# A change to a kernel

A Trainium2 kernel in raw Bass. Each change is traced through the code before it is run; then its result is given, and at the end why.

## The inputs

From the reference program:

~~~python
D_MODEL = 2048
BATCH = 1
SEQ = 256
DEPTH = 1
CHUNK = 64
N_MIXERS = 3
HEAD_DIM = 64
ROPE_THETA = 10000.0
MAX_START_FRAME = 4096
RMS_EPS = 1e-6
SUBLN_EPS = 1e-5
MASK_VALUE = -1e30
SWA_WINDOW = 128
SWA_WINDOW_CHUNKS = SWA_WINDOW // CHUNK
SWA_Q_HEADS = D_MODEL // HEAD_DIM
SWA_KV_HEADS = 8
SWA_GROUP = SWA_Q_HEADS // SWA_KV_HEADS
DIFF_HEADS = D_MODEL // (2 * HEAD_DIM)
DIFF_Q_BLOCK = 128
RWKV_HEAD = 64
RWKV_HEADS = D_MODEL // RWKV_HEAD
RWKV_DECAY_LORA = 96
RWKV_AAA_LORA = 96
RWKV_GATE_LORA = 256
RWKV_LNX_EPS = 64e-5
FFN_HIDDEN = ((8 * D_MODEL // 3 + 255) // 256) * 256
N_SWA_LAYERS = (DEPTH + N_MIXERS - 1) // N_MIXERS
N_DIFF_LAYERS = (DEPTH + N_MIXERS - 2) // N_MIXERS
N_RWKV_LAYERS = DEPTH // N_MIXERS
kernel_name = "hybrid_swa_diff_rwkv7_adaln_sandwich"
~~~

The reference program's inputs, by name, type and shape:

~~~text
x: float32 [1, 256, 2048]
c: float32 [1, 2048]
positions: int32 [1, 256]
mod_w: float32 [1, 2048, 12288]
mod_b: float32 [1, 12288]
norm_g: float32 [1, 4, 2048]
ffn_w_in: float32 [1, 2048, 11264]
ffn_w_out: float32 [1, 5632, 2048]
swa_w_qkv: float32 [1, 2048, 3072]
swa_w_o: float32 [1, 2048, 2048]
swa_sinks: float32 [1, 32]
diff_w_qkv: float32 [0, 2048, 6144]
diff_w_o: float32 [0, 2048, 2048]
diff_lambda: float32 [0, 4, 64]
diff_subln_g: float32 [0, 128]
rwkv_mu: float32 [0, 6, 2048]
rwkv_w_rkv: float32 [0, 3, 2048, 2048]
rwkv_w_o: float32 [0, 2048, 2048]
rwkv_w0: float32 [0, 2048]
rwkv_w1: float32 [0, 2048, 96]
rwkv_w2: float32 [0, 96, 2048]
rwkv_a0: float32 [0, 2048]
rwkv_a1: float32 [0, 2048, 96]
rwkv_a2: float32 [0, 96, 2048]
rwkv_g1: float32 [0, 2048, 256]
rwkv_g2: float32 [0, 256, 2048]
rwkv_k_k: float32 [0, 2048]
rwkv_k_a: float32 [0, 2048]
rwkv_r_k: float32 [0, 32, 64]
rwkv_lnx_g: float32 [0, 2048]
rwkv_lnx_b: float32 [0, 2048]
~~~

## The kernel

This version passes the check below. Parts that the changes do not touch are left out, as marked.

~~~python
from contextlib import ExitStack
import concourse.bass as bass
from concourse import mybir
P = 128
F32 = mybir.dt.float32
F32R = mybir.dt.float32r
I32 = mybir.dt.int32
ACT = mybir.ActivationFunctionType
ALU = mybir.AluOpType
AX = mybir.AxisListType
D = 2048
T = 256
HB = T // P
KT = D // P
N = 512
NB = D // N
HD = 64
HALF = HD // 2
CHUNK = 64
QH = D // HD
KVH = 8
KVW = KVH * HD
# ... lines 23 to 27 left out
WP = 4
# ... lines 29 to 38 left out
PI_IN = 3.1415925
TWO_PI = (6.28125, 0.0019350051879882812, 3.0199188e-07)
ROUND = 12582912.0
def after(q, s, n=1):
    return q + (s + n) // 4, (s + n) % 4
def build(nc, x, crow, cT, mod_h, pos, invf, mod_w, modbT, gT, w_qkv, w_o, sinks, w_in, w_out, out):
    with ExitStack() as ctx:
        def sb(name, shape, dt=F32):
            return ctx.enter_context(nc.sbuf_tensor(name, shape, dt))
        def sem(name):
            return ctx.enter_context(nc.semaphore(name))
# ... lines 50 to 54 left out
        hThi = sb("hThi", [P, KT, T], F32R)
        hTlo = sb("hTlo", [P, KT, T], F32R)
# ... lines 57 to 63 left out
        ropeC = sb("ropeC", [P, HB, HD])
        ropeS = sb("ropeS", [P, HB, HD])
        sinkp = sb("sinkp", [P, 2 * QH])
        sinkn = sb("sinkn", [P, 2 * QH])
# ... lines 68 to 77 left out
        def at(name, kb, shape, dt=F32):
            return nc.alloc_sbuf_tensor_at(name, shape, dt, offset=base + int(kb * 1024))
        x0 = at("x0", 32, [P, HB, D])
# ... lines 81 to 87 stand in the diff
        graw = [at(f"graw{s}", 8 * s, [P, GP * N])[:, :] for s in range(GRING)]
# ... lines 89 to 94 stand in the diff
        gacc2 = at("gacc2", 44, [P, 2, N])
        qT = at("qT", 48, [P, 4, 4, CHUNK])
        kT = at("kT", 52, [P, 4, T])
        vr = at("vr", 56, [P, HB, KVW])
        vS = at("vS", 60, [P, KVW])
        pS = at("pS", 62, [P, 2, 2, 4, P])
# ... lines 101 to 113 left out
        ps = ctx.enter_context(nc.psum_tensor("ps", [P, 8, N], F32))
# ... lines 115 to 118 left out
        hi_done, lo_half, lo_done = sem("hi_done"), sem("lo_half"), sem("lo_done")
        pe_done = sem("pe_done")
# ... lines 121 to 124 left out
        cz_zero, g_step, g_evac, reduced, mod_added = (
            sem(n) for n in ("cz_zero", "g_step", "g_evac", "reduced", "mod_added"))
        cb_in, g_in, gain_in, cb_pe = sem("cb_in"), sem("g_in"), sem("gain_in"), sem("cb_pe")
        c_in, k_in, x_in, x1_in = sem("c_in"), sem("k_in"), sem("x_in"), sem("x1_in")
        consts = sem("consts")
        id_zero, id_done = sem("id_zero"), sem("id_done")
        silu_c = sem("silu_c")
        setup = sem("setup")
        sines = sem("sines")
        tables = sem("tables")
# ... lines 135 to 140 stand in the diff
        sc_pe, rmax, m_ready, es_sum, es_done = (
            sem(n) for n in ("sc_pe", "rmax", "m_ready", "es_sum", "es_done"))
        p_exp, den_sum, r_ready, p_act = (
            sem(n) for n in ("p_exp", "den_sum", "r_ready", "p_act"))
        pt_pe, pt_act = sem("pt_pe"), sem("pt_act")
# ... lines 146 to 171 left out
        def _(sp):
            def load_w(q, s, src, first=False):
                if not first:
                    for done in (hi_done, lo_done):
                        sp.wait_ge(done, 4 * q + s - 3)
                sp.dma_start(raw[:, s], src).then_inc(w_loaded[s], 16)
# ... lines 178 to 182 left out
            def load_m(n, j):
# ... lines 184 to 186 left out
                src = mod_w[bass.ds(4 * (n - 4 if isinstance(n, int) and n < 8 else n - 8) + f, 1), :,
                            half * MHALF:(half + 1) * MHALF]
                sp.dma_start(mraw[:, j % 4], src.rearrange("a p k -> p (a k)")).then_inc(m_loaded[j % 4], 16)
            def block_src(w, r, col):
                return w[bass.ds(col, 1), r].rearrange("a p t n -> p (a t) n")
# ... lines 192 to 198 stand in the diff
                elif g < 40:
                    n, k = WO_ORDER[g - 24]
                    src = block_src(w_o, k, n)
                else:
                    src = block_src(w_in, g - 40, 0)
                load_w(g // 4, g % 4, src)
            def load_mods(m, count):
                for k in range(m, m + count):
                    load_m(vector_of(k), k % MPN)
# ... lines 208 to 210 left out
            load_first_w(0)
            load_first_w(1)
            for c in range(3):
                load_g(c + 1, 0)
# ... lines 215 to 286 stand in the diff
            load_w(10, 3, block_src(w_in, 3, 0))
            def f1_ahead(i, with_mod):
# ... lines 289 to 313 left out
        def _(act):
            A = nc.scalar.activation
            def hi(q, s):
                act.wait_ge(w_loaded[s], 16 * (q + 1))
                g = 4 * q + s
                if not isinstance(g, int):
                    act.wait_ge(pe_done, g - 1)
                elif g >= SRING:
                    act.wait_ge(pe_done, PE_FREES.get(g, g - 1))
                A(split_of(q, s)[0], raw[:, s], ACT.Copy).then_inc(hi_done, 1)
# ... lines 324 to 342 left out
            def sums_out(n):
                act.wait_ge(g_step, GP * (n + 1))
                if n >= 2:
                    act.wait_ge(reduced, n - 1)
                sums = gacc if n < 4 else gacc2
                A(sums[:, n % 2], ps[:, 6 + n % 2], ACT.Copy).then_inc(g_evac, 1)
            for b in range(HB):
                for r in range(4):
                    act.wait_ge(xt, 4 * b + r + 1)
                    A(nT[:, 4 * r:4 * r + 4, b * P:(b + 1) * P],
                      ps[:, X_BANKS[4 * b + r]].rearrange("p (k t) -> p k t", t=P), ACT.Copy).then_inc(nT_done, 1)
            def half_ready(sig, count, q, b):
                if b == 0:
# ... lines 356 to 384 stand in the diff
                act.wait_ge(m_ready, 2 * i + x + 1)
                for u in range(2):
# ... lines 387 to 393 left out
            def normalise(i, x):
                act.wait_ge(r_ready, 2 * i + x + 1)
                for u in range(2):
                    for t in range(4):
                        s = pS[:, x, u, t, 0:keys_of(x, t)]
                        p = A(s, s, ACT.Copy, scale=den[:, x, u, t:t + 1])
                    p.then_inc(p_act, 1)
            def pT_out(i):
                for x in range(2):
                    for u in range(2):
                        act.wait_ge(pt_pe, 4 * i + 2 * x + u + 1)
                        A(pT[:, x, u], ps[:, 2 + 2 * x + u], ACT.Copy).then_inc(pt_act, 1)
# ... lines 406 to 412 stand in the diff
                    act.wait_ge(qk_pe, 2 * i + e + 3)
                    A(qT[:, :, 2 * e:2 * e + 2].rearrange("p c m q -> p m c q"),
                      ps[:, 2 + e].rearrange("p (m c q) -> p m c q", m=2, c=4), ACT.Copy).then_inc(qT_done, 1)
            def oT_out(i):
                for x in range(2):
                    act.wait_ge(pv_pe, 2 * i + x + 1)
                    A(oThi[:, 4 * i:4 * i + 4, x * P:(x + 1) * P],
                      ps[:, 4 + x].rearrange("p (a t) -> p a t", t=P), ACT.Copy).then_inc(oThi_done, 1)
            def hi_of(g):
# ... lines 422 to 482 stand in the diff
            pT_out(3)
            oT_out(3)
            hi_of(31)
            def grow_evac(rnd, b0, n0):
                for e in range(2):
                    act.wait_ge(diag_pe, n0 + 2 * rnd + e + 1)
                    A(grow[:, bass.ds((2 * rnd + e) * N, N)], ps[:, b0 + e],
# ... lines 490 to 499 stand in the diff
            square_y(1)
            grow_evac(1, 6, 0)
            hi_of(37)
            hi_of(38)
            copy_y(2, 2)
# ... lines 505 to 511 stand in the diff
                    cs = slice(e * N, (e + 1) * N)
                    act.wait_ge(x1_done, 4 * b + e + 1)
                    A(y[:, b, cs], x1[:, b, cs], ACT.Square, accum_out=ssq[:, b, e:e + 1]).then_inc(x1sq, 1)
# ... lines 515 to 594 left out
            for n in range(HB * NB):
                act.wait_ge(y2_bank, n + 1)
                A(guT[:, 2 * n:2 * n + 2].rearrange("p k t -> p (k t)"), ps[:, n], ACT.Square,
                  accum_out=ssq[:, n // NB, n % NB:n % NB + 1]).then_inc(y2sq, 1)
            act.wait_ge(y2rs, 2)
            act.wait_ge(y2_gated, 8)
            A(gated(1, 3), gated(1, 3), ACT.Copy, scale=rstd[:, 5:6]).then_inc(y2_scaled, 1)
# ... lines 602 to 611 stand in the diff
                f, half = piece_of(j)
                done = done_of(n)
                dst = modT[:, bass.ds(4 * n + f, 1)]
                dve.wait_ge(m_loaded[j % 4], 16 * (done // 4 + j // 4 + 1))
# ... lines 616 to 620 left out
            count = [0]
            def link(ins):
                count[0] += 1
                ins.then_inc(setup, 1)
                dve.wait_ge(setup, count[0])
# ... lines 626 to 628 left out
            def lo_of(g):
                lo(g // 4, g % 4)
            def mods(m, count):
                for k in range(m, m + count):
                    mod(vector_of(k), k % MPN)
# ... lines 634 to 638 left out
            def modulate(c):
# ... lines 640 to 647 left out
                for k in range(4 * c, 4 * c + 4):
                    ins = V.tensor_scalar(nT[:, k], nT[:, k], acol[:, k:k + 1], modT[:, k:k + 1],
                                          ALU.mult, ALU.add)
                ins.then_inc(hf_done, 1)
            def h_lo(c):
# ... lines 653 to 664 stand in the diff
                                    ropeS[:, :, a:a + HALF].unsqueeze(2).broadcast_to([P, HB, 8, HALF]),
                                    ALU.mult).then_inc(rope_b, 1)
                yield
                dve.wait_ge(rope_a, n + 1)
# ... lines 669 to 720 stand in the diff
                    s = ps[:, 2:4].rearrange("p u (y w k) -> p u y w k", y=2, w=2)
                    V.tensor_reduce(mx[:, 0, :, 0:2], s[:, :, 0, :, 0:CHUNK], AX.X, ALU.max).then_inc(rmax, 1)
# ... lines 723 to 735 left out
            def denominator(i, u):
                dve.wait_ge(p_exp, 2 * i + u + 1)
                dve.wait_ge(es_done, 2 * i + u + 1)
                V.tensor_tensor(den[:, u], den[:, u], esink[:, u], ALU.add).then_inc(den_sum, 1)
                dve.wait_ge(den_sum, 2 * i + u + 1)
                V.reciprocal(den[:, u], den[:, u]).then_inc(r_ready, 1)
            def oT_lo(i):
                for x in range(2):
                    dve.wait_ge(oThi_done, 2 * i + x + 1)
                    hi4 = oThi[:, 4 * i:4 * i + 4, x * P:(x + 1) * P]
                    V.tensor_tensor(oTlo[:, 4 * i:4 * i + 4, x * P:(x + 1) * P],
# ... lines 747 to 842 stand in the diff
                                grow[:, cols].unsqueeze(1).broadcast_to([P, HB, cols.stop - cols.start]),
                                ALU.mult).then_inc(z_done, 1)
            def z_last(b):
                dve.wait_ge(ysq, 7 + b)
                V.tensor_tensor(y[:, b, 3 * N:], ps[:, b], grow[:, 3 * N:], ALU.mult).then_inc(z_done, 1)
# ... lines 848 to 882 left out
            def h2_lo(n):
                b, r = n // 4, n % 4
                dve.wait_ge(hhi2, n + 1)
                V.tensor_tensor(hTlo[:, 4 * r:4 * r + 4, b * P:(b + 1) * P],
                                hf[:, n % 2].rearrange("p (k t) -> p k t", t=P),
                                hThi[:, 4 * r:4 * r + 4, b * P:(b + 1) * P].bitcast(F32),
# ... lines 889 to 895 stand in the diff
            dve.wait_ge(ysq, 6)
            gate(slice(2 * N, 3 * N), 4)
            V.tensor_reduce(stat[:, 12:14], ssq[:, :, 0:3], AX.X, ALU.add).then_inc(ychain, 1)
            dve.wait_ge(ychain, 1)
            V.tensor_scalar(stat[:, 4:6], stat[:, 12:14], 1.0 / D, RMS_EPS, ALU.mult, ALU.add).then_inc(ychain, 1)
# ... lines 901 to 1077 left out
        def _(pe):
            mm = nc.tensor.matmul
            def split_ready(q, s, part):
                if part == 0:
                    pe.wait_ge(hi_done, 4 * q + s + 1)
                    pe.wait_ge(lo_half, 4 * q + s + 1)
                else:
                    pe.wait_ge(lo_done, 4 * q + s + 1)
            def three(dst, hi, lo, q, s, n, start, stop):
                high, low = split_of(q, s)
                mm(dst, hi, high[:, n], start=start, stop=False)
                mm(dst, hi, low[:, n], start=False, stop=False)
                return mm(dst, lo, high[:, n], start=False, stop=stop)
# ... lines 1091 to 1105 left out
            def turn(dst, src):
                return nc.tensor.transpose(dst, src, ident[:, :])
            def sums(n, js):
                for j in js:
                    p = GP * n + j
# ... lines 1111 to 1126 stand in the diff
                              start=True, stop=True)
                last.then_inc(reduced, 1)
# ... lines 1129 to 1136 stand in the diff
                last.then_inc(g_step, 1)
            pe.wait_ge(consts, 1)
            pe.wait_ge(cb_in, 16)
            for e in range(NB):
                mm(ps[:, e], ones[0:1, :], cb[0:1, e * N:(e + 1) * N], start=True, stop=True).then_inc(cb_pe, 1)
# ... lines 1142 to 1145 left out
            for b in range(HB):
                pe.wait_ge(xn, b + 1)
                for r in range(4):
                    if 4 * b + r >= 6:
                        pe.wait_ge(nT_done, 4 * b + r - 5)
                    for t in range(4):
                        last = turn(ps[:, X_BANKS[4 * b + r], t * P:(t + 1) * P], x0[:, b, (4 * r + t) * P:(4 * r + t + 1) * P])
# ... lines 1153 to 1170 stand in the diff
                        pe.wait_ge(p_act, 4 * i + 2 * x + u + 1)
                        for t in range(4):
                            last = turn(ps[:, 2 + 2 * x + u, t * P:(t + 1) * P], pS[:, x, u, t])
# ... lines 1174 to 1183 stand in the diff
            def q_turn(i):
# ... lines 1185 to 1190 stand in the diff
                                    qr[:, b, pr * P:(pr + 1) * P])
                    if pr % 2:
                        last.then_inc(qk_pe, 1)
# ... lines 1194 to 1200 stand in the diff
                    for y2 in range(2):
                        c = 2 * x + y2
                        keys = slice(max(c - 1, 0) * CHUNK, (c + 1) * CHUNK)
                        for w in range(2):
                            for u in range(2):
                                rows = slice(u * HD, (u + 1) * HD)
                                t = 2 * y2 + w
                                last = mm(ps[:, 2 + 2 * x + u, t * P:t * P + keys.stop - keys.start],
# ... lines 1209 to 1211 left out
            def outputs(i):
# ... lines 1213 to 1215 left out
                for x in range(2):
                    for y2 in range(2):
                        c = 2 * x + y2
                        for u in range(2):
                            cols = slice((2 * i + u) * HD, (2 * i + u + 1) * HD)
                            o = ps[u * HD:(u + 1) * HD, 4 + x].rearrange("p (m t) -> p m t", m=4)
                            v = (vr[0:CHUNK, 0, cols], vr[:, 0, cols], vS[:, cols], vr[:, 1, cols])[c]
                            rows = slice(0, CHUNK if c == 0 else P)
                            last = mm(o[:, :, y2 * CHUNK:(y2 + 1) * CHUNK], v,
# ... lines 1225 to 1299 stand in the diff
            scores(3)
            o_block(26, (1,))
            o_block(27)
# ... lines 1303 to 1327 left out
            def norm_turn(b):
                for r in range(4):
# ... lines 1330 to 1333 left out
                    bank = H2_BANKS[4 * b + r]
                    if b == 1 and bank in H2_BANKS[0:4]:
                        pe.wait_ge(hf2, H2_BANKS.index(bank) + 1)
                    for t in range(4):
                        k = 4 * r + t
# ... lines 1339 to 1345 stand in the diff
                    pe.wait_ge(gu_done, 2 * (i - 1) + b + 1)
                    for t in range(4):
                        last = turn(ps[:, 6 + b, t * P:(t + 1) * P], gu[:, b, t * P:(t + 1) * P])
                    last.then_inc(gu_pe, 1)
# ... lines 1350 to 1415 left out
SETUP_ANGLES = 17
# ... lines 1417 to 1420 left out
X_BANKS = (0, 1, 2, 3, 4, 5, 0, 1)
# ... lines 1422 to 1442 left out
    w_qkv = np.array(inputs["swa_w_qkv"])
# ... lines 1444 to 1472 left out
~~~

## The check

Each version is built for the chip and then run in the instruction-level simulator with its race detector on. The run must end, and the outputs must be finite and agree with the reference within bounds. A version can fail by a data race, a semaphore race, a deadlock, NaN or inf, wrong values, a read of memory that it has not written, or a refusal by the build. The simulator fills memory that was never written with NaN and refuses most reads of bytes that still belong to an earlier tile.

## Change 1, to the kernel above

~~~diff
--- before.py
+++ after.py
@@ -81,7 +81,7 @@
         nT = at("nT", 48, [P, KT, T])
         posi = at("posi", 72, [P, HB], I32)
         posf = at("posf", 73, [P, HB])
-        freq = at("freq", 74, [P, HALF])
+        freq = at("freq", 73.5, [P, HALF])
         ccol = at("ccol", 64, [P, KT])
         ccz = at("ccz", 78, [P, KT, 32])
         gacc = at("gacc", 67, [P, 2, N])
@@ -89,6 +89,8 @@
         oThi = at("oThi", 0, [P, KT, T], F32R)
         oTlo = at("oTlo", 16, [P, KT, T], F32R)
         qs = at("qs", 32, [P, HB, N])
+        qs0 = at("qs0", 70, [P, HB, N])
+        q1a, q1b, q1c = (at(f"q1{e}", kb, [P, HB, N]) for e, kb in (("a", 74), ("b", 32), ("c", 36)))
         qr = at("qr", 36, [P, HB, N])
         rtmp = at("rtmp", 40, [P, HB, N])
         kr = at("kr", 44, [P, HB, KVW])
@@ -135,6 +137,7 @@
         xsq, xms, xrs, xn, xt, nT_done = (sem(n) for n in ("xsq", "xms", "xrs", "xn", "xt", "nT_done"))
         a1, hf_done, hhi_done, h_ready = (sem(n) for n in ("a1", "hf_done", "hhi_done", "h_ready"))
         half_done, half_evac = sem("half_done"), sem("half_evac")
+        q1_pe, q1_evac, q1_add, q1_sum = sem("q1_pe"), sem("q1_evac"), sem("q1_add"), sem("q1_sum")
         rope_a, rope_b, rope_c = sem("rope_a"), sem("rope_b"), sem("rope_c")
         zeros, v_shift = sem("zeros"), sem("v_shift")
         qk_pe, qT_done, kT_done = sem("qk_pe"), sem("qT_done"), sem("kT_done")
@@ -192,7 +195,7 @@
             sp.dma_start(ccol[:, :], cT).then_inc(c_in, 16)
             sp.dma_start(cb[0:1, :], crow).then_inc(cb_in, 16)
             def load_first_w(g):
-                load_w(g // 4, g % 4, block_src(w_qkv, g // 3, (NB, NB + 1, 0)[g % 3]), first=g < 4)
+                load_w(g // 4, g % 4, block_src(w_qkv, g // 4, (NB, 0, NB + 1, 1)[g % 4]), first=g < 4)
             def load_block(g):
                 if g < 24:
                     src = block_src(w_qkv, g % 4, g // 4 - 2)
@@ -215,72 +218,65 @@
                 load_mods(8 * c + 8, 2)
                 load_g(c + 1, 1)
                 load_mods(8 * c + 10, 2)
-                load_first_w(3 * c + 2)
+                load_first_w(4 * c + 2)
                 load_g(c + 1, 2)
-                load_mods(8 * c + 12, 2)
+                load_first_w(4 * c + 3)
                 load_g(c + 1, 3)
-                load_mods(8 * c + 14, 2)
-                load_first_w(3 * c + 3)
-                load_first_w(3 * c + 4)
-            load_first_w(11)
-            load_mods(32, 1)
-            load_block(12)
-            load_mods(33, 3)
-            load_block(13)
-            load_block(14)
-            load_mods(36, 2)
-            load_block(15)
+                load_mods(8 * c + 12, 4)
+                load_first_w(4 * c + 4)
+                load_first_w(4 * c + 5)
+            load_first_w(14)
+            load_first_w(15)
+            load_mods(32, 2)
             load_block(16)
-            load_mods(38, 1)
+            load_mods(34, 1)
             load_block(17)
-            load_mods(39, 1)
+            load_mods(35, 2)
             load_block(18)
-            load_mods(40, 1)
             load_block(19)
-            load_mods(41, 2)
+            load_mods(37, 1)
             load_block(20)
-            load_mods(43, 1)
             load_block(21)
-            load_mods(44, 3)
+            load_mods(38, 2)
             load_block(22)
-            load_mods(47, 3)
+            load_mods(40, 3)
             load_block(23)
-            load_mods(50, 4)
+            load_mods(43, 2)
             load_block(24)
-            load_mods(54, 2)
+            load_mods(45, 2)
             load_block(25)
-            load_mods(56, 3)
+            load_mods(47, 1)
             load_block(26)
-            load_mods(59, 3)
+            load_mods(48, 4)
             load_block(27)
-            load_mods(62, 6)
+            load_mods(52, 1)
             load_block(28)
-            load_mods(68, 2)
+            load_mods(53, 5)
             load_block(29)
-            load_mods(70, 3)
+            load_mods(58, 2)
             load_block(30)
-            load_mods(73, 2)
+            load_mods(60, 3)
             load_block(31)
-            load_mods(75, 2)
+            load_mods(63, 3)
             load_block(32)
-            load_mods(77, 3)
+            load_mods(66, 3)
             load_block(33)
+            load_mods(69, 5)
+            load_block(34)
+            load_mods(74, 6)
+            load_block(35)
             load_mods(80, 3)
-            load_block(34)
-            load_mods(83, 2)
-            load_block(35)
-            load_mods(85, 2)
             load_block(36)
-            load_mods(87, 2)
+            load_mods(83, 3)
             load_block(37)
-            load_mods(89, 3)
+            load_mods(86, 3)
             sp.wait_ge(oT_ready, 8)
             for b in range(HB):
                 sp.dma_start(x1[:, b], x[b * P:(b + 1) * P, :]).then_inc(x1_in, 16)
             load_block(38)
-            load_mods(92, 3)
+            load_mods(89, 4)
             load_block(39)
-            load_mods(95, 1)
+            load_mods(93, 3)
             load_block(40)
             load_w(10, 1, block_src(w_in, 1, 0))
             load_w(10, 2, block_src(w_in, 2, 0))
@@ -356,29 +352,34 @@
                     act.wait_ge(sig, count)
                 else:
                     act.wait_ge(pe_done, 4 * q + 4)
+            def q1_part(c, b):
+                if b == 0:
+                    act.wait_ge(q1_pe, c + 1)
+                else:
+                    act.wait_ge(pe_done, 4 * c + 4)
+                A((q1a, q1b, q1c)[c][:, b], ps[:, 6 + c % 2], ACT.Copy).then_inc(q1_evac, 1)
+            def kqv_out(e, b):
+                act.wait_ge(half_done if b == 0 else pe_done, e + 1 if b == 0 else 13 + e)
+                if e == 0:
+                    act.wait_ge(q1_add, 1)
+                A((qs, qs0, vr)[e][:, b], ps[:, 2 * e + b], ACT.Copy).then_inc(half_evac, 1)
             sums_out(0)
+            hi(0, 0)
             for c in range(4):
                 act.wait_ge(hf_done, c + 1)
                 A(hThi[:, 4 * c:4 * c + 4], nT[:, 4 * c:4 * c + 4], ACT.Copy).then_inc(hhi_done, 1)
-                for g in range(3 * c, 3 * c + 3):
-                    hi(g // 4, g % 4)
-                if c < 3:
-                    sums_out(c + 1)
+                hi(c, 1)
                 if c == 0:
                     act.wait_ge(setup, SETUP_ANGLES)
                     A(ropeC[:, :, 0:HALF], ropeC[:, :, 0:HALF], ACT.Sin).then_inc(sines, 1)
                     A(ropeS[:, :, HALF:], ropeS[:, :, HALF:], ACT.Sin).then_inc(sines, 1)
-            for e, dst in enumerate((qs, vr, qs)):
-                for b in range(HB):
-                    act.wait_ge(half_done if b == 0 else pe_done, e + 1 if b == 0 else 10 + e)
-                    if e == 2 and b == 0:
-                        act.wait_ge(rope_c, 1)
-                    A(dst[:, b], ps[:, 2 * e + b], ACT.Copy).then_inc(half_evac, 1)
-                if e == 0:
-                    hi(3, 0)
-            act.wait_ge(half_evac, 4)
-            act.dma_start(vS[0:CHUNK], vr[CHUNK:P, 0]).then_inc(v_shift, 16)
-            act.dma_start(vS[CHUNK:P], vr[0:CHUNK, 1]).then_inc(v_shift, 16)
+                if c < 3:
+                    hi(c, 2)
+                    hi(c, 3)
+                    q1_part(c, 0)
+                    sums_out(c + 1)
+                    hi(c + 1, 0)
+                    q1_part(c, 1)
             def keys_of(x, t):
                 return CHUNK if x == 0 and t < 2 else P
             def probs(i, x):
@@ -406,7 +407,7 @@
             def kT_out():
                 for e in range(2):
                     act.wait_ge(qk_pe, e + 1)
-                    A(kT[:, 2 * e:2 * e + 2].rearrange("p a t -> p (a t)"), ps[:, 4 + e],
+                    A(kT[:, 2 * e:2 * e + 2].rearrange("p a t -> p (a t)"), ps[:, 2 + e],
                       ACT.Copy).then_inc(kT_done, 1)
             def qT_out(i):
                 for e in range(2):
@@ -422,61 +423,81 @@
                 hi(g // 4, g % 4)
             def evac_q(i, b):
                 if b == 0:
-                    act.wait_ge(rope_c, i + 2)
-                half_ready(half_done, i + 4, 3 + i, b)
+                    act.wait_ge(rope_c, i + 1)
+                half_ready(half_done, i + 2, 2 + i, b)
                 A(qs[:, b], ps[:, b], ACT.Copy).then_inc(half_evac, 1)
-            hi_of(13)
-            for i in range(3):
-                g = 12 + 4 * i
-                if i == 2:
-                    sums_out(6)
-                if i:
-                    normalise(i - 1, 0)
-                    normalise(i - 1, 1)
-                hi_of(g + 2)
-                if i == 1:
-                    sums_out(5)
-                if i:
-                    pT_out(i - 1)
-                else:
-                    kT_out()
-                qT_out(i)
-                if i:
-                    oT_out(i - 1)
-                hi_of(g + 3)
-                probs(i, 0)
-                hi_of(g + 4)
-                if i != 1:
-                    sums_out((4, None, 7)[i])
-                evac_q(i, 0)
-                evac_q(i, 1)
-                hi_of(g + 5)
-                probs(i, 1)
+            kqv_out(0, 0)
+            kqv_out(0, 1)
+            hi_of(14)
+            kqv_out(1, 0)
+            kqv_out(1, 1)
+            hi_of(15)
+            kqv_out(2, 0)
+            kT_out()
+            kqv_out(2, 1)
+            act.wait_ge(half_evac, 6)
+            act.dma_start(vS[0:CHUNK], vr[CHUNK:P, 0]).then_inc(v_shift, 16)
+            act.dma_start(vS[CHUNK:P], vr[0:CHUNK, 1]).then_inc(v_shift, 16)
+            hi_of(16)
+            qT_out(0)
+            hi_of(17)
+            probs(0, 0)
+            probs(0, 1)
+            hi_of(18)
+            normalise(0, 0)
+            normalise(0, 1)
+            sums_out(4)
+            hi_of(19)
+            pT_out(0)
+            qT_out(1)
+            oT_out(0)
+            evac_q(2, 0)
+            hi_of(20)
+            probs(1, 0)
+            evac_q(2, 1)
+            hi_of(21)
+            probs(1, 1)
+            hi_of(22)
+            normalise(1, 0)
+            normalise(1, 1)
+            sums_out(5)
+            hi_of(23)
+            pT_out(1)
+            qT_out(2)
+            oT_out(1)
+            hi_of(24)
+            probs(2, 0)
+            evac_q(3, 0)
+            sums_out(6)
+            probs(2, 1)
+            evac_q(3, 1)
+            hi_of(25)
+            normalise(2, 0)
+            normalise(2, 1)
+            hi_of(26)
+            sums_out(7)
             def copy_y(w, bank):
                 for b in range(HB):
                     if b == 0:
-                        act.wait_ge(half_done, 7 + w)
+                        act.wait_ge(half_done, 6 + w)
                     else:
                         act.wait_ge(pe_done, (32, 33, 36)[w])
                     A(y[:, b, w * N:(w + 1) * N], ps[:, bank + b], ACT.Copy).then_inc(half_evac, 1)
             def square_y(w):
                 for b in range(HB):
-                    act.wait_ge(half_evac, 12 + 2 * w + b + 1)
+                    act.wait_ge(half_evac, 10 + 2 * w + b + 1)
                     if w or b:
                         act.wait_ge(ysq, 2 * w + b)
                     A(junk[:, :], y[:, b, w * N:(w + 1) * N], ACT.Square,
                       accum_out=ssq[:, b, w:w + 1]).then_inc(ysq, 1)
-            normalise(2, 0)
-            normalise(2, 1)
-            hi_of(26)
             pT_out(2)
             qT_out(3)
             oT_out(2)
             hi_of(27)
             probs(3, 0)
             hi_of(28)
+            hi_of(29)
             probs(3, 1)
-            hi_of(29)
             normalise(3, 0)
             normalise(3, 1)
             hi_of(30)
@@ -490,10 +511,10 @@
                       ACT.Copy).then_inc(grow_done, 1)
             hi_of(32)
             hi_of(33)
-            copy_y(0, 6)
+            copy_y(0, 0)
             square_y(0)
             hi_of(34)
-            copy_y(1, 0)
+            copy_y(1, 6)
             grow_evac(0, 4, 0)
             hi_of(35)
             hi_of(36)
@@ -505,7 +526,7 @@
             hi_of(39)
             square_y(2)
             def squares_y3(b):
-                half_ready(half_done, 10, 9, b)
+                half_ready(half_done, 9, 9, b)
                 A(y[:, b, 3 * N:], ps[:, b], ACT.Square, accum_out=ssq[:, b, 3:4]).then_inc(ysq, 1)
             def squares_x1(b):
                 for e in range(4):
@@ -602,10 +623,12 @@
         @block.vector
         def _(dve):
             V = nc.vector
-            def lo(q, s):
-                dve.wait_ge(hi_done, 4 * q + s + 1)
+            def lo(q, s, parts=(0, 1)):
+                if 0 in parts:
+                    dve.wait_ge(hi_done, 4 * q + s + 1)
                 high, low = split_of(q, s)
-                for k, done in ((slice(0, 2), lo_half), (slice(2, 4), lo_done)):
+                for part in parts:
+                    k, done = ((slice(0, 2), lo_half), (slice(2, 4), lo_done))[part]
                     V.tensor_tensor(low[:, k], raw[:, s, k], high[:, k].bitcast(F32),
                                     ALU.subtract).then_inc(done, 1)
             def mod(n, j):
@@ -653,12 +676,21 @@
                 dve.wait_ge(hhi_done, c + 1)
                 V.tensor_tensor(hTlo[:, 4 * c:4 * c + 4], nT[:, 4 * c:4 * c + 4],
                                 hThi[:, 4 * c:4 * c + 4].bitcast(F32), ALU.subtract).then_inc(h_ready, 1)
-            def rope_parts(n, half_count, dst):
-                dve.wait_ge(half_evac, half_count)
-                x4 = qs[:].rearrange("p b (h d) -> p b h d", d=HD)
+            def q1_total(b):
+                if b == 0:
+                    dve.wait_ge(q1_pe, 4)
+                    dve.wait_ge(rope_c, 1)
+                else:
+                    dve.wait_ge(pe_done, 16)
+                V.tensor_tensor(qs[:, b], q1a[:, b], ps[:, 6 + b], ALU.add).then_inc(q1_sum, 1)
+            def rope_parts(n, arrived, count, src, dst):
+                dve.wait_ge(arrived, count)
+                if n:
+                    dve.wait_ge(rope_c, n)
+                x4 = src[:].rearrange("p b (h d) -> p b h d", d=HD)
                 t4 = rtmp[:].rearrange("p b (h d) -> p b h d", d=HD)
                 V.tensor_tensor(dst.rearrange("p b (h d) -> p b h d", d=HD),
-                                qs[:].rearrange("p b (h d) -> p b h d", d=HD),
+                                src[:].rearrange("p b (h d) -> p b h d", d=HD),
                                 ropeC[:].unsqueeze(2).broadcast_to([P, HB, 8, HD]), ALU.mult).then_inc(rope_a, 1)
                 for a, b in ((0, HALF), (HALF, 0)):
                     V.tensor_tensor(t4[:, :, :, a:a + HALF], x4[:, :, :, b:b + HALF],
@@ -669,52 +701,53 @@
                 dve.wait_ge(rope_b, 2 * n + 2)
                 V.tensor_tensor(dst, dst, rtmp[:], ALU.add).then_inc(rope_c, 1)
                 yield
+            def angles():
+                dve.wait_ge(k_in, 48)
+                link(V.tensor_copy(posf[:, :], posi[:, :]))
+                link(V.tensor_tensor(ropeS[:, :, HALF:], posf[:, :].unsqueeze(2).broadcast_to([P, HB, HALF]),
+                                     freq[:, :].unsqueeze(1).broadcast_to([P, HB, HALF]), ALU.mult))
+                link(V.tensor_scalar(sinkn[:, :], sinkp[:, :], -1.0, None, ALU.mult))
+                turns = ropeC[:, :, HALF:]
+                ang, angc = ropeS[:, :, HALF:], ropeC[:, :, 0:HALF]
+                link(V.tensor_scalar(angc, ang, 0.0, None, ALU.add))
+                for r, shift in ((ang, 0.0), (angc, 0.25)):
+                    link(V.tensor_scalar(turns, r, 1.0 / (2.0 * 3.141592653589793), shift, ALU.mult, ALU.add))
+                    link(V.tensor_scalar(turns, turns, ROUND, -ROUND, ALU.add, ALU.add))
+                    for part in TWO_PI:
+                        link(V.scalar_tensor_tensor(r, turns, -part, r, ALU.mult, ALU.add))
+                link(V.tensor_scalar(angc, angc, 1.5707963267948966, PI_IN, ALU.add, ALU.min))
+                link(V.tensor_scalar(angc, angc, -PI_IN, None, ALU.max))
+                link(V.tensor_scalar(ang, ang, PI_IN, -PI_IN, ALU.min, ALU.max))
+                assert count[0] == SETUP_ANGLES
             mods(4, 4)
             dve.wait_ge(nT_done, 8)
             dve.wait_ge(gain_in, 16)
             for c in range(4):
                 modulate(c)
+                lo(c, 0, (0,))
                 h_lo(c)
-                lo_of(3 * c)
+                lo(c, 0, (1,))
+                if c == 0:
+                    angles()
                 if c < 3:
                     mods(8 * c + 8, 2)
-                lo_of(3 * c + 1)
+                if c == 3:
+                    dve.wait_ge(q1_evac, 6)
+                    V.tensor_tensor(q1a[:], q1a[:], q1c[:], ALU.add).then_inc(q1_add, 1)
+                lo(c, 1)
                 if c < 3:
-                    mods(8 * c + 10, 3)
-                    lo_of(3 * c + 2)
-                    mods(8 * c + 13, 3)
-                if c == 0:
-                    dve.wait_ge(k_in, 48)
-                    link(V.tensor_copy(posf[:, :], posi[:, :]))
-                    link(V.tensor_tensor(ropeS[:, :, HALF:], posf[:, :].unsqueeze(2).broadcast_to([P, HB, HALF]),
-                                         freq[:, :].unsqueeze(1).broadcast_to([P, HB, HALF]), ALU.mult))
-                    link(V.tensor_scalar(sinkn[:, :], sinkp[:, :], -1.0, None, ALU.mult))
-                    turns = ropeC[:, :, HALF:]
-                    ang, angc = ropeS[:, :, HALF:], ropeC[:, :, 0:HALF]
-                    link(V.tensor_scalar(angc, ang, 0.0, None, ALU.add))
-                    for r, shift in ((ang, 0.0), (angc, 0.25)):
-                        link(V.tensor_scalar(turns, r, 1.0 / (2.0 * 3.141592653589793), shift, ALU.mult, ALU.add))
-                        link(V.tensor_scalar(turns, turns, ROUND, -ROUND, ALU.add, ALU.add))
-                        for part in TWO_PI:
-                            link(V.scalar_tensor_tensor(r, turns, -part, r, ALU.mult, ALU.add))
-                    link(V.tensor_scalar(angc, angc, 1.5707963267948966, PI_IN, ALU.add, ALU.min))
-                    link(V.tensor_scalar(angc, angc, -PI_IN, None, ALU.max))
-                    link(V.tensor_scalar(ang, ang, PI_IN, -PI_IN, ALU.min, ALU.max))
-                    assert count[0] == SETUP_ANGLES
+                    mods(8 * c + 10, 2)
+                    if c == 2:
+                        dve.wait_ge(q1_evac, 4)
+                        V.tensor_tensor(q1a[:], q1a[:], q1b[:], ALU.add).then_inc(q1_add, 1)
+                    lo(c, 2)
+                    lo(c, 3)
+                    mods(8 * c + 12, 4)
                 if c == 1:
                     dve.wait_ge(sines, 2)
                     V.tensor_copy(ropeC[:, :, HALF:], ropeC[:, :, 0:HALF])
                     V.tensor_scalar(ropeS[:, :, 0:HALF], ropeS[:, :, HALF:], -1.0, None,
                                     ALU.mult).then_inc(tables, 1)
-            dve.wait_ge(h_ready, 4)
-            V.memset(pS[:, 0, :, 0:2, CHUNK:], 0.0).then_inc(zeros, 1)
-            mods(32, 2)
-            lo_of(11)
-            keys = rope_parts(0, 2, kr[:])
-            next(keys)
-            next(keys)
-            lo_of(12)
-            mods(34, 1)
             def max_and_sinks(i, x):
                 dve.wait_ge(sc_pe, 2 * i + x + 1)
                 if x == 0:
@@ -747,96 +780,103 @@
                                     ps[:, 4 + x].rearrange("p (a t) -> p a t", t=P), hi4.bitcast(F32),
                                     ALU.subtract).then_inc(oT_ready, 1)
             def gate_mod(c):
-                bank = (6, 7, 6, 0)[c]
+                bank = 6 + c % 2
                 cols = slice(2 * KT + 4 * c, 2 * KT + 4 * c + 4)
                 dve.wait_ge(reduced, 5 + c)
                 V.tensor_tensor(modT[:, cols], ps[:, bank, 0:4], mbias[:, cols], ALU.add).then_inc(mod_added, 1)
             def rope_q(i):
-                turned = rope_parts(1 + i, 2 * (3 + i), qr[:])
+                turned = rope_parts(1 + i, half_evac if i > 1 else q1_sum, 2 * (2 + i) if i > 1 else 2, qs, qr[:])
                 next(turned)
                 next(turned)
-            rope_q(0)
-            lo_of(13)
-            mods(35, 1)
+            dve.wait_ge(h_ready, 4)
+            V.memset(pS[:, 0, :, 0:2, CHUNK:], 0.0).then_inc(zeros, 1)
+            mods(32, 1)
+            keys = rope_parts(0, half_evac, 2, qs, kr[:])
+            next(keys)
             lo_of(14)
-            mods(36, 1)
+            next(keys)
+            first_q = rope_parts(1, half_evac, 4, qs0, qr[:])
+            next(first_q)
             lo_of(15)
-            mods(37, 1)
+            next(first_q)
+            mods(33, 1)
+            q1_total(0)
+            lo_of(16)
+            q1_total(1)
             max_and_sinks(0, 0)
             max_and_sinks(0, 1)
-            mods(38, 1)
+            lo_of(17)
+            mods(34, 1)
             denominator(0, 0)
-            lo_of(16)
+            mods(35, 1)
+            rope_q(1)
+            denominator(0, 1)
+            lo_of(18)
+            mods(36, 3)
+            lo_of(19)
+            gate_mod(0)
             mods(39, 1)
-            rope_q(1)
-            lo_of(17)
-            denominator(0, 1)
-            gate_mod(0)
-            mods(40, 3)
-            lo_of(18)
-            mods(43, 3)
             oT_lo(0)
-            lo_of(19)
-            gate_mod(1)
-            mods(46, 2)
+            mods(40, 1)
+            lo_of(20)
             max_and_sinks(1, 0)
             max_and_sinks(1, 1)
-            mods(48, 2)
+            mods(41, 2)
             denominator(1, 0)
-            lo_of(20)
-            mods(50, 2)
+            lo_of(21)
+            mods(43, 1)
             rope_q(2)
-            lo_of(21)
             denominator(1, 1)
-            mods(52, 3)
             lo_of(22)
-            gate_mod(2)
-            mods(55, 3)
+            mods(44, 4)
+            lo_of(23)
+            gate_mod(1)
             oT_lo(1)
-            lo_of(23)
-            mods(58, 3)
+            mods(48, 1)
+            lo_of(24)
             max_and_sinks(2, 0)
             max_and_sinks(2, 1)
-            mods(61, 3)
+            mods(49, 2)
             denominator(2, 0)
-            lo_of(24)
-            mods(64, 2)
+            mods(51, 3)
+            denominator(2, 1)
+            lo_of(25)
             rope_q(3)
-            lo_of(25)
-            denominator(2, 1)
+            mods(54, 2)
+            gate_mod(2)
+            lo_of(26)
+            mods(56, 3)
+            oT_lo(2)
             gate_mod(3)
-            mods(66, 3)
-            lo_of(26)
-            mods(69, 2)
-            oT_lo(2)
             lo_of(27)
-            mods(71, 2)
             max_and_sinks(3, 0)
             max_and_sinks(3, 1)
+            mods(59, 3)
+            denominator(3, 0)
             lo_of(28)
-            mods(73, 3)
-            denominator(3, 0)
+            mods(62, 3)
             lo_of(29)
             denominator(3, 1)
+            mods(65, 5)
+            lo_of(30)
+            mods(70, 4)
+            oT_lo(3)
+            mods(74, 2)
+            lo_of(31)
             mods(76, 3)
-            lo_of(30)
-            mods(79, 2)
-            oT_lo(3)
-            lo_of(31)
-            mods(81, 2)
             lo_of(32)
             dve.wait_ge(oT_ready, 8)
             dve.wait_ge(mod_added, 8)
             V.tensor_tensor(vcol[:, :], modT[:, 2 * KT:3 * KT], gcol[:, 1], ALU.mult).then_inc(vc, 1)
-            mods(83, 2)
+            mods(79, 3)
             lo_of(33)
-            mods(85, 3)
+            mods(82, 3)
             lo_of(34)
-            mods(88, 3)
+            mods(85, 4)
             lo_of(35)
-            mods(91, 2)
+            mods(89, 3)
             lo_of(36)
-            mods(93, 2)
+            mods(92, 3)
             def gate(cols, count):
                 dve.wait_ge(grow_done, count)
                 V.tensor_tensor(y[:, :, cols], y[:, :, cols],
@@ -889,7 +929,7 @@
                                 ALU.subtract).then_inc(h2_ready, 1)
             lo_of(37)
             mods(95, 1)
-            dve.wait_ge(half_evac, 16)
+            dve.wait_ge(half_evac, 14)
             dve.wait_ge(ysq, 4)
             gate(slice(0, 2 * N), 4)
             lo(9, 2)
@@ -1111,16 +1151,14 @@
                     pe.wait_ge(g_loaded[p % GRING], 16 * (p // GRING + 1))
                     if n >= 2 and j == 0:
                         pe.wait_ge(mod_added, n - 1)
+                        pe.wait_ge(q1_evac, 2 * n - 2)
                     for t in range(4):
                         last = mm(ps[32 * t:32 * t + 32, 6 + n % 2], ccz[:, 4 * j + t],
                                   graw[p % GRING][:, t * N:(t + 1) * N], start=j == 0, stop=j == GP - 1)
                     last.then_inc(g_step, 1)
-            def columns(n, bank=None):
+            def columns(n):
                 pe.wait_ge(g_evac, n + 1)
-                if bank is None:
-                    bank = 6 + n % 2
-                else:
-                    pe.wait_ge(half_evac, 11)
+                bank = 6 + n % 2
                 acc = gacc if n < 4 else gacc2
                 for f in range(4):
                     last = mm(ps[:, bank, f:f + 1], acc[:, n % 2, f * P:(f + 1) * P], ones[:, 0:1],
@@ -1129,8 +1167,10 @@
             def gate_sums(p):
                 n, j = p // GP, p % GP
                 pe.wait_ge(gate_loaded[p % 2], 16 * ((p - 16) // 2 + 1))
-                if j == 0:
-                    pe.wait_ge(mod_added, (3, 4, 5, 6)[n - 4])
+                if j == 0 and n < 6:
+                    pe.wait_ge(q1_sum, n - 3)
+                elif j == 0:
+                    pe.wait_ge(mod_added, n - 1)
                 for t in range(4):
                     last = mm(ps[32 * t:32 * t + 32, 6 + n % 2], ccz[:, 4 * j + t],
                               graw[(1, 3)[p % 2]][:, t * N:(t + 1) * N], start=j == 0, stop=j == GP - 1)
@@ -1153,18 +1193,33 @@
                     last.then_inc(xt, 1)
                 sums(0, (2 + b,))
             columns(0)
+            def last_q(c, b):
+                if b == 0 and c == 3:
+                    pe.wait_ge(q1_evac, 6)
+                elif b and c < 3:
+                    pe.wait_ge(q1_evac, 2 * c + 1)
+                for t in range(WP):
+                    if b == 0 and t % 2 == 0:
+                        split_ready(c, 3, t // 2)
+                    k = WP * c + t
+                    last = three(ps[:, 6 + (b if c == 3 else c % 2)], hThi[:, k, b * P:(b + 1) * P],
+                                 hTlo[:, k, b * P:(b + 1) * P], c, 3, t, t == 0, t == WP - 1)
+                last.then_inc(pe_done if b else q1_pe, 1)
             for c in range(4):
                 pe.wait_ge(h_ready, c + 1)
-                for e in range(3):
-                    g = 3 * c + e
-                    if e < 2 or c == 3:
-                        project(g // 4, c, hThi, hTlo, 2 * e, half_done, slot=g % 4)
-                        if c < 3:
-                            sums(c + 1, (2 * e, 2 * e + 1))
-                    else:
-                        project(g // 4, c, hThi, hTlo, 2 * e, half_done, slot=g % 4, halves=(0,))
-                        columns(c + 1)
-                        project(g // 4, c, hThi, hTlo, 2 * e, half_done, slot=g % 4, halves=(1,))
+                project(c, c, hThi, hTlo, 0, half_done, slot=0)
+                if c < 3:
+                    sums(c + 1, (0,))
+                project(c, c, hThi, hTlo, 2, half_done, slot=1)
+                if c < 3:
+                    sums(c + 1, (1,))
+                    project(c, c, hThi, hTlo, 4, half_done, slot=2, halves=(0,))
+                    sums(c + 1, (2,))
+                    last_q(c, 0)
+                    sums(c + 1, (3,))
+                    project(c, c, hThi, hTlo, 4, half_done, slot=2, halves=(1,))
+                    columns(c + 1)
+                    last_q(c, 1)
             def p_turn(i):
                 for x in range(2):
                     for u in range(2):
@@ -1174,10 +1229,10 @@
                         last.then_inc(pt_pe, 1)
             def k_turn():
                 pe.wait_ge(rope_c, 1)
-                pe.wait_ge(half_evac, 6)
+                pe.wait_ge(half_evac, 4)
                 for i in range(4):
                     for b in range(HB):
-                        last = turn(ps[:, 4 + i // 2, (2 * (i % 2) + b) * P:(2 * (i % 2) + b + 1) * P],
+                        last = turn(ps[:, 2 + i // 2, (2 * (i % 2) + b) * P:(2 * (i % 2) + b + 1) * P],
                                     kr[:, b, i * P:(i + 1) * P])
                     if i % 2:
                         last.then_inc(qk_pe, 1)
@@ -1185,6 +1240,8 @@
                 pe.wait_ge(rope_c, i + 2)
                 if i:
                     pe.wait_ge(pt_act, 4 * i - 2)
+                else:
+                    pe.wait_ge(kT_done, 2)
                 for pr in range(4):
                     for b in range(HB):
                         last = turn(ps[:, 2 + pr // 2, (2 * (pr % 2) + b) * P:(2 * (pr % 2) + b + 1) * P],
@@ -1194,7 +1251,7 @@
             def scores(i):
                 pe.wait_ge(qT_done, 2 * i + 2)
                 if i == 0:
-                    pe.wait_ge(kT_done, 2)
+                    pe.wait_ge(half_evac, 6)
                 else:
                     pe.wait_ge(oT_ready, 2 * i)
                 for x in range(2):
@@ -1225,75 +1282,69 @@
                                       pT[rows, x, u, y2 * 256:(y2 + 1) * 256], start=True, stop=True)
                     last.then_inc(pv_pe, 1)
             def q_block(g, halves=(0, 1)):
-                i = g // 4 - 3
-                project(g // 4, g % 4, hThi, hTlo, 0, half_done, (half_evac, 1 if i == 0 else 5 + 2 * i),
-                        halves=halves)
+                project(g // 4, g % 4, hThi, hTlo, 0, half_done, (half_evac, 1 if g < 20 else 7), halves=halves)
             def o_block(g, halves=(0, 1), ends=(0, 3)):
                 n, k = WO_ORDER[g - 24]
                 pe.wait_ge(oT_ready, 2 * k + 2)
-                bank = (6, 0, 2, 0)[n]
-                if n < 2 and k == 0:
-                    pe.wait_ge(mod_added, 7 + n)
-                free = ((g_evac, 7), (half_evac, 11), (pt_act, 13), (half_evac, 15))[n]
+                bank = (0, 6, 2, 0)[n]
+                free = ((half_evac, 9), (mod_added, 7), (pt_act, 13), (half_evac, 11))[n]
                 project(g // 4, k, oThi, oTlo, bank, half_done, free, slot=g % 4, halves=halves, ends=ends)
-            q_block(12, (0,))
+            project(3, 3, hThi, hTlo, 4, half_done, slot=2, halves=(0,))
+            k_turn()
+            project(3, 3, hThi, hTlo, 4, half_done, slot=2, halves=(1,))
+            last_q(3, 0)
+            q_turn(0)
+            last_q(3, 1)
+            scores(0)
+            q_block(16, (0,))
             gate_sums(16)
-            q_block(12, (1,))
+            q_block(16, (1,))
             gate_sums(17)
-            q_block(13, (0,))
-            k_turn()
-            q_block(13, (1,))
-            q_turn(0)
+            q_block(17, (0,))
             gate_sums(18)
-            q_block(14, (0,))
-            scores(0)
-            q_block(14, (1,))
+            q_block(17, (1,))
             gate_sums(19)
-            q_block(15, (0,))
-            gate_sums(20)
-            q_block(15, (1,))
-            gate_sums(21)
+            q_block(18, (0,))
+            p_turn(0)
+            q_block(18, (1,))
             columns(4)
-            q_block(16, (0,))
-            gate_sums(22)
-            q_block(16, (1,))
-            gate_sums(23)
-            q_block(17, (0,))
-            p_turn(0)
-            q_block(17, (1,))
             q_turn(1)
             outputs(0)
+            gate_sums(20)
+            q_block(19, (0,))
+            scores(1)
+            q_block(19, (1,))
+            gate_sums(21)
+            q_block(20, (0,))
+            gate_sums(22)
+            q_block(20, (1,))
+            gate_sums(23)
+            q_block(21, (0,))
             gate_sums(24)
+            q_block(21, (1,))
             columns(5)
-            q_block(18, (0,))
-            scores(1)
-            q_block(18, (1,))
+            p_turn(1)
+            q_block(22, (0,))
+            q_turn(2)
+            outputs(1)
             gate_sums(25)
-            q_block(19, (0,))
+            q_block(22, (1,))
+            scores(2)
             gate_sums(26)
-            q_block(19, (1,))
+            q_block(23, (0,))
             gate_sums(27)
-            q_block(20, (0,))
+            q_block(23, (1,))
             gate_sums(28)
-            q_block(20, (1,))
+            o_block(24, (0,))
             gate_sums(29)
             columns(6)
-            q_block(21, (0,))
-            p_turn(1)
-            q_block(21, (1,))
-            q_turn(2)
-            outputs(1)
+            o_block(24, (1,))
             gate_sums(30)
-            q_block(22, (0,))
-            scores(2)
-            q_block(22, (1,))
+            o_block(25, (0,))
             gate_sums(31)
-            q_block(23)
-            o_block(24)
-            columns(7, 0)
-            o_block(25, (0,))
             p_turn(2)
             o_block(25, (1,))
+            columns(7)
             q_turn(3)
             outputs(2)
             o_block(26, (0,))
@@ -1339,7 +1390,7 @@
                         last = turn(ps[:, bank, t * P:(t + 1) * P], y[:, b, k * P:(k + 1) * P])
                     last.then_inc(n2_pe, 1)
             pe.wait_ge(grow_done, 4)
-            pe.wait_ge(half_evac, 18)
+            pe.wait_ge(half_evac, 16)
             norm_turn(0)
             def gu_turn(i):
                 for b in range(HB):
~~~

### Trace

1. Hunks in order.
- SBUF: `freq` moves to 73.5 KiB. New are `qs0` (70–74), `q1a` (74–78), `q1b` (32–36, over `qs`) and `q1c` (36–40, over `qr`). New semaphores: `q1_pe`, `q1_evac`, `q1_add`, `q1_sum`.
- SP: 16 first weight blocks instead of 12; mods re-spaced.
- ACT: new `q1_part` and `kqv_out`; `kT_out` reads banks 2,3; `half_done`/`half_evac` counts shift; `copy_y` banks swap.
- DVE: `lo` split by part, `q1_total`, `rope_parts` with a source, `angles`, `gate_mod` banks 6,7.
- PE: `last_q` into banks 6/7, new waits in `sums`, `gate_sums`, `q_turn`, `scores`; `o_block` banks (0,6,2,0).

2. Do the counts hold? `pe_done` rises once per weight block, in order g=4c..4c+3: slot 2's second half precedes `last_q(c, 1)`. `q1_part(c,1)` waits 4c+4, and `kqv_out` waits 13, 14, 15 for blocks 12–14. `half_done` is 1–3 for k, q0, v and 4, 5 for q2, q3 (`i + 2`). The o blocks give 6 onward (`6 + w`, 9). `half_evac` is 1–6 from `kqv_out`, 7–10 from `evac_q`, 11–16 from `copy_y`. That matches `10 + 2 * w + b + 1`, 14, 16 and rope_q's `2 * (2 + i)` = 8, 10. The mods run 8..31, then 32..95 without gaps on both SP and DVE.

3. First loop, banks 6/7. At c=0 `sums(1)` uses bank 7 and `last_q(0,·)` bank 6. At c=1 they use 6 and 7, at c=2 they use 7 and 6.
- `last_q(c,0)` writes bank 6+c%2, last read by the mod add of `columns(c)`. `h_ready >= c+1` follows `modulate(c)`, whose wait lines (640–647) are left out.
- `last_q(c,1)` waits `q1_evac >= 2c+1`. `sums(n)` waits `q1_evac >= 2n-2`: 2 for n=2 (both copies of bank 6) and 4 for n=3 (bank 7).
- `last_q(1,0)` takes bank 7 after `h_ready >= 2`, which follows `modulate(1)`. `last_q(3,0)` waits 6.
- `last_q(3,0)` and `last_q(3,1)` use banks 6 and 7, read by `q1_total`. `gate_sums(16)` waits `q1_sum >= 1` and `gate_sums(20)` waits 2.
These accesses are ordered.

4. Does the first loop stall? ACT's `hi(c,2)` waits `pe_done >= 4c+1` and `hi(c,3)` waits 4c+2 (`PE_FREES` is left out). `hi(c+1,0)` waits 4c+3, given by slot 2 half 1, which follows `sums(c+1,(3,))` and needs nothing later on ACT. `columns(c+1)` needs `sums_out(c+1)`, which precedes `hi(c+1,0)`. The DVE wait `q1_evac >= 4` at c=2 is met before ACT's `hi(2,1)`, and the wait for 6 at c=3 likewise. SP's `load_first_w(4c+3)` needs `lo_done >= 4c`, and `4c+5` needs `lo(c,1)`; `load_mods(8c+12,4)` needs mods up to 8c+11, done before `lo(c,2)`. No cycle appears.

5. Aliases.
- `q1b` and `q1c` overlay `x0`, finished before `nT_done`.
- `kqv_out(0)` writes `qs` over `q1b` after `q1_add >= 1`, the add that read `q1b`.
- `qs0` (70–74) covers `posi`, `posf`, `freq` and the last KiB of `gacc` (67–71). `angles` finished (ACT waited `setup`). `columns(3)` precedes the c=3 projections that `half_done >= 2` follows.
- `q1a` starts at 74; `freq` ends at 73.625. `ccz` starts at 78.
- `qr` overlays `q1c`, read by the second add (`q1_add` 2). `first_q` writes `qr` after `half_evac >= 4`, hence after `pe_done >= 14`, hence `lo_done >= 14` from `lo(3,1)`. That instruction follows the add on DVE. Nothing waits for `q1_add >= 2` directly, so the order passes through a later DVE completion.

6. Is the read of `q1a` by the second add ordered after the first add's write? Both are on DVE. The second waits `q1_evac >= 6` only. The chain through other engines: the first add precedes `lo(2,2)` and `lo(2,3)`. `last_q(2,0)` waits on those, `q1_part(2,0)` follows, and `q1_evac` 5 and 6 follow. `q1_total(0)` reads `q1a` after `q1_pe >= 4`, which needs `lo(3,3)`, later on DVE than the second add. Both chains assume a DVE completion implies earlier DVE completions, with many instructions between. The passing code's `tables` semaphore shows no printed wait, so its ropes may rest on such a chain.

7. `q1_total` writes `qs` after `rope_c >= 1`, which itself waited on `rope_a` and `rope_b`. `rope_q(1)` waits `q1_sum >= 2` and `rope_c >= 2`, and overwrites `qr`, which `q_turn(0)` reads. `max_and_sinks(0,·)` waited `sc_pe`, which follows `qT_done`, closing that. `rope_q(3)` similarly follows `max_and_sinks(2,·)`. `evac_q(2,0)` waits `rope_c >= 3`, `evac_q(3,0)` waits 4.

8. Banks 2–5. `k_turn` writes 2,3 after `half_evac >= 4`, the q0 copies. `q_turn(0)` waits `kT_done >= 2`. `scores(0)` waits `qT_done >= 2` and `half_evac >= 6`, the v copies out of 4,5. ACT's `kT_out` needs `qk_pe` from `k_turn`, which follows only slot 2 half 0, so `kqv_out(2,0)` can pass first.

9. Banks 0,1. `q_block(16)` names (half_evac, 1); bank 1 is covered by the earlier wait for 6. `q_block(20)` names 7; how `project` handles the second half is left out. Independently, `gate_sums(22)` and earlier PE steps do not wait for 8, but the passing `5 + 2 * i` also named only the b=0 copy, which implies a per-half count inside `project`. `o_block` n=0 names 9; n=3 names 11 for banks 0,1, now evacuated by `copy_y(0, 0)` as 11, 12.

10. Gate banks. `gate_sums(24)` (n=6, bank 6) waits `mod_added >= 5`, from `gate_mod(0)`. `gate_sums(28)` waits 6. `o_block` n=1 takes banks 6,7 with (mod_added, 7): bank 6 is freed by `gate_mod(2)` and bank 7 by `gate_mod(3)` = 8 under the per-half count. `WO_ORDER` is left out. `columns(7)` precedes block 26, and `gate_mod(3)` precedes `lo_of(27)` on DVE, so blocks 27 onward follow it. If block 26 is n=1, its second half comes after `scores(3)`, which waits `oT_ready >= 6`; `gate_mod(3)` then needs only `reduced >= 8`.

11. Late stalls? `columns(6)` needs `sums_out(6)`, after `evac_q(3,0)`; that needs `q_block(23,(0,))`, earlier on PE. `p_turn(2)` needs `normalise(2,·)` and the denominators, whose `probs(2,1)` precedes. `columns(7)` needs `sums_out(7)` after `hi_of(26)` (`pe_done >= 25`, block 24) and `gate_sums(31)`, both earlier. DVE's `lo_of(26)` follows `gate_mod(2)`. `columns(4)` needs `sums_out(4)` after `normalise(0,1)`; `denominator(0,1)` follows `rope_q(1)` and precedes `lo_of(18)`, which `q_block(18,(0,))` needs. ACT's `hi_of(18)` precedes `normalise`, so this resolves. The `gate_loaded` issue lines are left out.

12. Forecast. No certain fault appears in the printed lines. The riskiest new accesses are the same-engine reuses of `q1a` and `q1c`/`qr`, which have no direct wait on `q1_add >= 2`. They are closed by `dve.wait_ge(q1_evac, 6)`, `dve.wait_ge(q1_pe, 4)` and `dve.wait_ge(arrived, count)`, each downstream of later DVE completions. A race report there is possible, but a pass is more likely.

Verdict before the run: it passes the check (chance of passing: 62 in 100).

### Result

The version passed the check. It also gave the right result on a Trainium2 chip.

## Why change 1 passed

A near version failed with a data race:

~~~text
RaceCondition: Single-core race (core 0)
WRITE(rtmp_69) without proper synchronization with prior op READ(rtmp_69) which is DVE instruction #154, but this WRITE is only synchronized with DVE instructions through #151.
Prior Instruction I-1899 : DVE TensorTensor wait:S[rope_b]>=2 out=[dt.float32@kr_70_set:[[1024, 128], [1, 1024]]] in=[dt.float32@kr_70_set:[[1024, 128], [1, 1024]], dt.float32@rtmp_69_set:[[1024, 128], [1, 1024]]] op=AluOpType.add  update:S[rope_c]++1
[cut]
~~~

From that version to this one:

~~~diff
--- before.py
+++ after.py
@@ -686,4 +686,6 @@
             def rope_parts(n, arrived, count, src, dst):
                 dve.wait_ge(arrived, count)
+                if n:
+                    dve.wait_ge(rope_c, n)
                 x4 = src[:].rearrange("p b (h d) -> p b h d", d=HD)
                 t4 = rtmp[:].rearrange("p b (h d) -> p b h d", d=HD)
~~~

The easiest place to break is the scratch `rtmp`, shared by every rope. The change puts the first query rope close behind the key rope on VectorE: `next(keys)` issues `V.tensor_tensor(dst, dst, rtmp[:], ALU.add).then_inc(rope_c, 1)`, which reads `rtmp`, and `next(first_q)` follows at once and writes `t4`, a view of `rtmp`. Its own wait, `half_evac >= 4`, counts the `qs0` copies, and `kqv_out` waits on no `rope_c`. The line that closes the gap is `dve.wait_ge(rope_c, n)`: for n=1 it waits for that add.

Without it, the near version's message names the read, I-1899 (`kr` plus `rtmp`, DVE #154), and a write to `rtmp` synchronized only through #151. The write is not printed; it is likely the `t4` multiply of `first_q`. The rule comes from the message: on VectorE a write after a read on the same engine needs a wait or an explicit drain that covers the read's completion. The Trainium skill (VectorE: DVE Perf Modes) measures only the read-after-write case on that engine; no chip run of the near version is shown.

In the earlier kernel `rope_q(0)` waited `half_evac >= 6`, behind the ScalarE copy that waited `act.wait_ge(rope_c, 1)`.

The `q1a` and `q1c`/`qr` reuses were accepted through waits downstream of later DVE completions.

The trace in hindsight. Steps 5 and 6 decided it by closing the `q1a` and `qr` reuses through later DVE completions; the race detector accepted those chains, which settles that doubt for the check. The trace missed the tightest place: it never names `rtmp`, and step 7 cites the `rope_c >= n` wait only for `rope_q(1)`, not for `first_q` (n=1), where it is needed. Steps 3, 4, 9, 10 and 11 rested on left-out lines (`modulate`'s waits, `PE_FREES`, the inferred per-half count in `project`, `WO_ORDER`, the `gate_loaded` loads); the pass shows no fault there.

To carry over. When a reorder brings two users of one scratch buffer closer on the same engine, or removes a cross-engine wait that used to sit between them, list that scratch by name and find the semaphore chain from the earlier read's completion to the later write.
